# A change to a kernel

A Trainium2 kernel in raw Bass. Each change is traced through the code before it is run; then its result is given, and at the end why.

## The inputs

From the reference program:

~~~python
D_MODEL = 1024
BATCH = 1
SEQ = 256
DEPTH = 2
CHUNK = 64
Q_BLOCK = 128
HEAD_DIM = 64
A_HEADS = 4
B_HEADS = 8
C_HEADS = 8
IDX_HEADS = 4
IDX_DIM = 64
TOPK_MAX = 256
N_BRANCHES = 3
D_FF = 4 * D_MODEL
PLE_DIM = 256
ROPE_THETA = 10000.0
EPS = 1e-6
A_QK = A_HEADS * 2 * HEAD_DIM
A_V = A_HEADS * 2 * HEAD_DIM
A_WIDTH = A_V
B_WIDTH = B_HEADS * HEAD_DIM
C_WIDTH = C_HEADS * HEAD_DIM
IN_SPLITS = (A_QK, A_QK, A_V, B_WIDTH, B_WIDTH, B_WIDTH, C_WIDTH, C_WIDTH, C_WIDTH,
             IDX_HEADS * IDX_DIM, IDX_DIM, IDX_HEADS, N_BRANCHES * D_MODEL)
W_IN_COLS = (2 * A_QK + A_V + 3 * B_WIDTH + 3 * C_WIDTH + IDX_HEADS * IDX_DIM + IDX_DIM
             + IDX_HEADS + N_BRANCHES * D_MODEL)
RET_HEADS = 4
RET_DK = 128
RET_DV = 256
RET_QK = RET_HEADS * RET_DK
RET_V = RET_HEADS * RET_DV
ROPE_BASE = 10000.0
HG_HEADS = 8
HG_DK = 128
HG_DV = 128
HG_K = HG_HEADS * HG_DK
HG_V = HG_HEADS * HG_DV
HG_BLOCK = 16
SWA_HQ = 16
SWA_HKV = 4
SWA_HD = 64
SWA_WINDOW = 128
def setup_inputs(seed=0):
    out = dict(first_inputs(seed))
    for name, value in second_inputs(seed + 1).items():
        if name != "x":
            out[name + "_2"] = value
    return out
def setup_inputs(seed=0):
    import zlib
    import numpy as np
    out = dict(_drawn_inputs(seed))
    spreads = {}
    factors = {'c_q_norm': 4.73,
     'c_k_norm': 4.968,
     'ple_norm': 4.416,
     'hgrn_norm_g_2': 24.697,
     'swa_sinks_2': 31.155}
    for name, (base, spread) in spreads.items():
        noise = np.random.default_rng([zlib.crc32(name.encode()), seed]).standard_normal(out[name].shape)
        drawn = base * np.exp(spread * noise) if base else spread * noise
        out[name] = __import__('jax').numpy.asarray(drawn.astype(out[name].dtype))
    for name, factor in factors.items():
        out[name] = (out[name] * factor).astype(out[name].dtype)
    return out
~~~

## The kernel

This version passes the check below. Parts that the changes do not touch are left out, as marked.

~~~python
import math
from contextlib import ExitStack
import numpy as np
import concourse.bass as bass
from concourse import mybir
F32 = mybir.dt.float32
F32R = mybir.dt.float32r
I32 = mybir.dt.int32
ALU = mybir.AluOpType
ACT = mybir.ActivationFunctionType
AX = mybir.AxisListType.X
P = 128
S = 256
T = S // P
D = 1024
KD = D // P
HD = 64
CH = 64
NB = 512
RAW = 4
SPLIT = 3
KT = 4
TILE = KT * NB
DEPTH = 2
# ... lines 25 to 27 left out
HG_PAIR = 2 * HG_BLOCK
# ... lines 29 to 31 left out
N_EXPERTS = 8
# ... lines 33 to 76 left out
    at, n = {}, 0
    for name, a in parts.items():
        at[name] = (n, a.shape[1])
# ... lines 80 to 87 left out
def column_tiles(name, layer, rows, c0, n, role="block", block=None):
# ... lines 89 to 103 left out
            new = list(column_tiles(up, layer, KD, c, w, "up", j))
        last = late_up and j == len(blocks) - 1
# ... lines 106 to 112 left out
def block_to_turn(tiles, n):
    if n + 1 < len(tiles) and tiles[n + 1].get("before_down") and tiles[n + 1]["k"] == 0:
        return next(tile for tile in tiles if tile.get("behind_up"))
    if n + 1 < len(tiles) and tiles[n + 1].get("behind_up"):
        return None
    late = n >= 1 and tiles[n - 1]["block"] == tiles[n]["block"]
    if tiles[n]["role"] == "down" and tiles[n]["first"] and late:
        return tiles[n]
    if n + 1 < len(tiles) and tiles[n + 1]["role"] == "down" and tiles[n + 1]["first"]:
        if tiles[n + 1]["block"] != tiles[n]["block"]:
            return tiles[n + 1]
    return None
def in_two_rows(part):
    part["tiles"][0:2] = [dict(part["tiles"][0], row=k * P, rows=2, k=k, last=k == KD - 2) for k in range(0, KD, 2)]
    part["beside"] = {n + 2 if n > 1 else n: step for n, step in part["beside"].items()}
    return part
def product(use, name, of_layer, c0, n, rows=KD, **kw):
# ... lines 130 to 133 left out
def by_tokens(banks=None):
# ... lines 135 to 137 left out
def schedule():
    out = []
    ALL = [0, 1, 2, 3]
    def add(kind, **kw):
        out.append(dict(kind=kind, **kw))
# ... lines 143 to 147 left out
    for l in range(DEPTH):
# ... lines 149 to 174 left out
        products(product("merge", "w_br_c", l, 0, D, rows=4, lhs="YC", gate="G", first_branch=False, given=yc, source=True,
                         turns={1: [(merged, [0, 1], 3)]}),
                 product("resid", "w_out", l, 0, D, lhs="HT", alpha=1.0, turned=merged, source=True,
                         turns={0: [(merged, [2, 3], 3)], 3: [(x, [0, 1], 0)]}))
        xp = turned("X", "HT", gain=("ple_norm", l), banks=[0, 1, 6, 7])
        up_down = list(ffn_tiles(None, "w_up", "w_down", l, [(c, NB) for c in range(0, 4 * D, NB)], False))
        add("mlp", use="relu2", norm=True, scaled=True, tiles=up_down, alpha=1.0, source=True, turned=x, ple=l,
            turns={0: [(x, [2, 3], 2)], len(up_down) - 1: [(xp, [0, 1], 2)]})
# ... lines 183 to 190 left out
    for l in range(DEPTH):
        x = by_tokens() if l else turned("X", "HT")
        products(product("copy", "w_in_2", l, 0, 3072, lhs="HT", first=0, layer=l, turned=x,
                         turns={} if l else {0: [(x, [0, 1], 0), (x, [2, 3], 2)]},
# ... lines 195 to 217 left out
        products(product("merge", "swa_w_out_2", l, 0, D, lhs="YS", gate="GS", first_branch=False, given=ys, source=True,
                         turns={3: [(merged, [0, 1], 0)]}),
                 product("resid", "w_o_2", l, 0, D, lhs="HT", alpha=ALPHA, layer=l, turned=merged, load=2 * l + 1,
                         turns={0: [(merged, [2, 3], 3)]}, beside={2: "ln_stats"}), token_end=2 * l + 1, router_next=l % 2 == 1)
# ... lines 222 to 234 left out
def build(nc, a, out, const_at):
    stages = schedule()
    with ExitStack() as ctx:
        def sb(name, shape, dt=F32):
            return ctx.enter_context(nc.sbuf_tensor(name, [P] + shape, dt))
        def sem(name):
            return ctx.enter_context(nc.semaphore(name))
# ... lines 242 to 245 left out
        X = sb("x_residual", [T, D])
        HT = [sb(f"h_transposed_{part}", [KD, S], F32R) for part in ("high", "low")]
        YT = [sb(f"y_transposed_{part}", [KD, S], F32R) for part in ("high", "low")]
        RTR = sb("router_high_low", [KD, 2 * N_EXPERTS], F32R)
        at_projected = nc.sbuf_base
        PR = sb("projected", [T, 4992])
# ... lines 252 to 258 left out
        PT = sb("weights_transposed", [2, 384])
# ... lines 260 to 263 left out
        RSTD = sb("rsqrt", [32])
# ... lines 265 to 268 left out
        at = [0, 6 * KD, 6 * KD + DEPTH * 5 * HD, 6 * KD + DEPTH * (5 * HD + P), 6 * KD + DEPTH * (5 * HD + P + 16)]
# ... lines 270 to 291 left out
        PS = ctx.enter_context(nc.psum_tensor("banks", [P, 8, NB], F32))
# ... lines 293 to 298 left out
        buf = dict(X=X, HT=HT, PLE=PLE, YT=YT, P=PR, GB=GB, YH=YH, G=G, GS=GS, MERGED=MERGED, S0=S0, S1=S1, S2=S2)
# ... lines 300 to 304 left out
        LOGF = [y.rearrange("p k s -> p (k s)").rearrange("p (t d) -> p t d", t=T) for y in YT]
        operand = dict(HT=[x.rearrange("p k (t c) -> p k t c", t=T) for x in HT],
                       YT=[x.rearrange("p k (t c) -> p k t c", t=T) for x in YT],
# ... lines 308 to 313 left out
        SM = S2f[:, 0:768].rearrange("p (h k) -> p h k", h=2)
        KI = S2f[:, 1792:2048].rearrange("p (t d) -> p t d", t=T)
        IR = [b.rearrange("p (h k) -> p h k", h=2) for b in (S2f[:, 768:1536], S1f[:, 1024:1792])]
        IDXM = S1f[:, 1536:1920]
        IS, ISW, EQ, GT, EQT = (S2f[:, i * 384:(i + 1) * 384] for i in range(5))
        by_tile = lambda x: (x[:, 0:P], x[:, P:3 * P])
        SQ = sb("square_sums", [T])
# ... lines 321 to 326 stand in the diff
        STATE = S1f[:, 0:1024].rearrange("p (s v) -> p s v", s=8)
        HA = S1f[:, 1024:1536].rearrange("p (b t q) -> p b t q", b=2, t=T)
        QS = S1f[:, 1536:2048].rearrange("p (b q) -> p b q", b=2)
        LAMB = PR[:, 0, 1536:1536 + DEPTH * 4 * HD].rearrange("p (l i d) -> p l i d", l=DEPTH, i=4)
        HID = PRf[:, 0:2048].rearrange("p (b t c) -> p b t c", b=2, t=T)
        SG = PRf[:, 2048:4096].rearrange("p (b t c) -> p b t c", b=2, t=T)
        HIDT = [y.rearrange("p (b k) s -> p b k s", b=2) for y in YT]
# ... lines 334 to 339 left out
        XG = [[by_feature(h.rearrange("p k s -> p (k s)")[:, 0:1024]) for h in HT],
              [by_feature(QKT_R.rearrange("p a c -> p (a c)")), by_feature(YT[1].rearrange("p k s -> p (k s)")[:, 1024:2048])]]
        XROWS = [[PR_R[:, 0, 1024:2048], PR_R[:, 1, 3648:4672]], [X_R[:, t] for t in range(T)]]
        YE = [h.rearrange("p k s -> p (k s)")[:, 1024:2048].rearrange("p (b c) -> p b c", b=2) for h in HT]
# ... lines 344 to 351 left out
        low_ready = sem("weights_low_ready")
        tile_used = sem("tile_used")
        x_high = sem("transposed_high_ready")
# ... lines 355 to 403 left out
        silu_ready = sem("silu_ready")
        xsilu_ready = sem("expert_silu_ready")
        hid_high = sem("hidden_high_ready")
        hid_low = sem("hidden_low_ready")
        xh_high = sem("expert_hidden_high_ready")
        hidden_ready = sem("hidden_ready")
        hid_turned = sem("hidden_turned")
# ... lines 411 to 438 left out
        class Count:
            def __init__(self):
                self.n = {}
            def of(self, name):
                return self.n.get(name, 0)
            def add(self, name, k=1):
                self.n[name] = self.n.get(name, 0) + k
                return self.n[name]
        for n, st in enumerate(stages):
# ... lines 448 to 455 left out
        N_PAIRS = dict(A=4, C=4, W=8)
# ... lines 457 to 463 left out
        def plan_of(st):
            steps, (before, after), hold = steps_of(st), st["lead"], st.get("hold", 0)
            inner, N = steps[before + after:len(steps) - hold], N_PAIRS[st["use"]]
# ... lines 467 to 471 left out
            return next((n for n, tile in enumerate(p["tiles"]) if tile["last"] and "parts" not in p), 1)
        def second_block(p):
            return [tile for tile in p["tiles"] if tile["block"] == 1 and tile["last"]][0]
        def beside_of(p, n):
            return p.get("beside", {}).get(n, "").split(" + ") if n in p.get("beside", {}) else []
        J = D_EXP // NB
# ... lines 478 to 492 left out
        for st in stages:
# ... lines 494 to 499 left out
                for t, _, _ in turns_of(st, len(st["tiles"]) - 1):
# ... lines 501 to 509 left out
                    h += len(part["tiles"])
                for n, tile in enumerate(part["tiles"]):
# ... lines 512 to 518 left out
                    if tile["last"]:
# ... lines 520 to 538 left out
        def split_view(low, h, tile):
            if h < STATIC:
                return tile_view((WH, WL)[low], h % SPLIT, tile)
            buffer = (ring_high, ring_low)[low][(h - STATIC) % RING_SPLIT]
            return buffer[:, 0:tile["rows"] * tile["width"]].rearrange("p (k c) -> p k c", k=tile["rows"])
        def tile_view(buffer, slot, tile):
            return buffer[:, slot, 0:tile["rows"] * tile["width"]].rearrange("p (k c) -> p k c", k=tile["rows"])
        def raw_view(h, tile):
            buffer = raw[:, h % RAW] if h < STATIC else ring[(h - STATIC) % RING]
            return buffer[:, 0:tile["rows"] * tile["width"]].rearrange("p (k c) -> p k c", k=tile["rows"])
        def mlp_bank(st, tile):
            if st["use"] == "swiglu":
                return 2 * st["q"] if tile["role"] == "gate" else 2 * (1 - st["q"])
            return 2 * ((tile["block"] + st["q"]) % 2)
        def silus_before(stage):
            return sum(st["tiles"][-1]["block"] + 1 for st in stages if st["kind"] == "mlp" and st["h0"] < stage["h0"])
        static_tiles = [tile for st in stages if st["kind"] != "experts" for part in parts_of(st) for tile in part["tiles"]]
        seen = 0
        for st in stages:
# ... lines 558 to 560 left out
        block = ctx.enter_context(nc.Block())
# ... lines 562 to 578 left out
                        tile = st["tiles"][h % EXPERT]
# ... lines 580 to 595 left out
        def _(pe):
# ... lines 597 to 602 left out
                for k in range(part * tile["rows"] // parts, (part + 1) * tile["rows"] // parts):
                    begin, end = first and k == 0, last and k == tile["rows"] - 1
# ... lines 605 to 644 left out
                            tr = nc.tensor.transpose(PS[:, t["banks"][b], k * P:(k + 1) * P], X[:, b // 2, col:col + P], ident)
# ... lines 646 to 648 left out
                            tr = nc.tensor.transpose(PS[:, t["banks"][b], at:at + P],
                                                     buf[t["src"]][:, i, t["cols"][k]:t["cols"][k] + P], ident)
                    tr.then_inc(turned, 1)
                    turned_in[t["banks"][b]] = t["low"][b]
            def turn_in(st, t, banks):
                if st["kind"] == "index":
                    pe.wait_ge(qk_copied, c.of("qk"))
                elif t["source"] != "x":
                    enter(st["n"])
                turn_banks(t, banks)
# ... lines 659 to 666 left out
                tile, x = p["tiles"][n], operand[p["lhs"]]
# ... lines 668 to 675 left out
                tile_products(p["h0"] + n, tile, [PS[:, 2 * tile["pair"] + t, 0:tile["width"]] for t in range(T)],
                              lambda half, k, t: x[half][:, p.get("chunk", 0) + tile["k"] + k, t],
                              tile["k"] == 0, tile["last"], part=part, parts=parts, tokens=tokens, signal=signal)
# ... lines 679 to 691 left out
                parts = p["tiles"][n]["rows"] if at else 1
# ... lines 693 to 761 left out
            def pairs(st):
                use = st["use"]
                N = N_PAIRS[use]
# ... lines 765 to 852 left out
            def sticks(st):
# ... lines 854 to 862 left out
                for n in range(4):
# ... lines 864 to 872 left out
                    for h in range(2):
# ... lines 874 to 877 left out
                        mm = nc.tensor.matmul(PS[:, 5 + h, S:S + P], C("later"), lg[:, S:S + P], start=True, stop=True)
# ... lines 879 to 887 left out
            def retention(st):
# ... lines 889 to 899 left out
                for n in range(RET_HEADS):
# ... lines 901 to 911 left out
                    for t in range(T):
                        for kt in range(t + 1):
                            mm = nc.tensor.matmul(PS[:, 6 + n % 2, t * S:(t + 1) * S],
                                                  PT[:, n % 2, (kt + t) * P:(kt + t + 1) * P],
                                                  PR[:, kt, 1024 + n * S:1024 + (n + 1) * S], start=kt == 0, stop=kt == t)
                    mm.then_inc(ret_values, 1)
            def hgrn_scale(st):
                fill = steps_of(st)
                def sums(t):
                    if t:
                        pe.wait_ge(hg_sums_read, c.add("hg_sums"))
                    for bank, which in ((4, FROM_MIDDLE), (6, PAIR_LATER)):
                        for nb in range(2):
                            for half in range(2):
                                mm = nc.tensor.matmul(PS[:, bank + nb, :], which, LOGF[half][:, t, nb * NB:(nb + 1) * NB],
                                                      start=half == 0, stop=half == 1)
                    mm.then_inc(hg_sums, 1)
# ... lines 929 to 935 left out
                for n in range(HG_HEADS):
                    for t in range(T):
                        o = (n * T + t) * 8
                        mm = nc.tensor.matmul(PS[:, 4, o:o + 8], S0[:, t, n * P:(n + 1) * P], C("in_pair"),
                                              start=True, stop=True)
                mm.then_inc(hg_decay_full, 1)
# ... lines 942 to 944 left out
            def hgrn_heads(st):
                blocks = S // HG_PAIR
                per_tile = P // HG_PAIR
                def scores(n):
                    z = qk_turned_in()
                    c.add("hg_scores")
                    for t in range(T):
                        mm = nc.tensor.matmul(PS[:, 7, t * P:(t + 1) * P], z[:, S + t * P:S + (t + 1) * P],
                                              z[:, t * P:(t + 1) * P], start=True, stop=True)
                    mm.then_inc(hg_scores, 1)
                def keys_values(n):
# ... lines 956 to 958 left out
                    for g in range(blocks - 1):
                        t, r = g // per_tile, g % per_tile
                        rows = slice(HG_PAIR * r, HG_PAIR * (r + 1))
                        mm = nc.tensor.matmul(PS[:, 2 + r, t * P:(t + 1) * P], S2[rows, t, n * P:(n + 1) * P],
                                              PR[rows, t, 1024 + n * P:1024 + (n + 1) * P], start=True, stop=True,
                                              tile_position=(rows.start, 0))
                    mm.then_inc(kv_full, 1)
                def output(n):
# ... lines 967 to 971 left out
                    for t in range(T):
                        nc.tensor.matmul(PS[:, bank, t * P:(t + 1) * P], HA[:, n % 2, t, :],
                                         PR[:, t, 1024 + n * P:1024 + (n + 1) * P], start=t == 0, stop=True,
                                         skip_group_check=True)
                    for g in range(1, blocks):
# ... lines 977 to 979 left out
                        mm = nc.tensor.matmul(PS[HG_PAIR * r:HG_PAIR * (r + 1), bank, t * P:(t + 1) * P],
                                              QS[:, n % 2, g * HG_PAIR:(g + 1) * HG_PAIR], STATE[:, (k - 1) % 8],
                                              start=False, stop=True, tile_position=(0, HG_PAIR * r),
                                              skip_group_check=True)
                        mm.then_inc(state_used, 1)
                def start_head(n):
                    if c.of("hg_scores"):
                        pe.wait_ge(hg_masked, c.of("hg_scores"))
# ... lines 988 to 1003 left out
            def mlp(st):
                two = st["use"] == "swiglu"
                tiles = st["tiles"]
                n_blocks = tiles[-1]["block"] + 1
                def gate_by_token(n, tokens):
                    if n == 0 and tokens == [0]:
                        by_act, by_dve = st["free"][0]
                        pe.wait_ge(act_evac, by_act)
                        pe.wait_ge(dve_evac, by_dve)
                    bank, w = mlp_bank(st, tiles[n]), tiles[n]["width"]
# ... lines 1014 to 1019 stand in the diff
                    if "token_begin" in st and n < 2:
                        continue
                    j, w = tile["block"], tile["width"]
                    bank = mlp_bank(st, tile)
                    inner = turns_of(st, n)
                    for t, banks, part in inner:
# ... lines 1026 to 1032 stand in the diff
                        for i in range(turned_block["rows"]):
                            for t in range(T):
                                at = (i % 2) * S + t * P
                                tr = nc.tensor.transpose(PS[:, mlp_bank(st, dict(role="up", block=tb)) + i // 2, at:at + P],
                                                         HID[:, tb % 2, t, i * P:(i + 1) * P], ident)
                        tr.then_inc(hid_turned, 1)
                    if tile["role"] != "down":
                        if tile["k"] == 0:
# ... lines 1041 to 1048 stand in the diff
                                pe.wait_ge(dve_evac, by_dve)
                        out_of = [PS[:, bank + t, 0:w] for t in range(T)]
                        lhs = lambda part, k, t: HT[part][:, tile["k"] + k, t * P:(t + 1) * P]
                        first, last = tile["k"] == 0, tile["last"]
                    else:
                        if tile["first"]:
                            pe.wait_ge(hid_low, c.add("hid"))
                        out_of = [PS[:, 4 + 2 * t + tile["half"], :] for t in range(T)]
                        lhs = lambda part, k, t: HIDT[part][:, j % 2, k, t * P:(t + 1) * P]
                        first, last = j == 0, j == n_blocks - 1
                    if "token_end" in st and n >= len(tiles) - 2:
                        ends = ends + [(st["h0"] + n, tile, out_of, lhs, first, last)] if n == len(tiles) - 1 else [(st["h0"] + n, tile, out_of, lhs, first, last)]
                        if n == len(tiles) - 1:
# ... lines 1062 to 1067 stand in the diff
                        for t, banks, at in inner:
                            if at == part and at:
                                turn_in(st, t, banks)
                        tile_products(st["h0"] + n, tile, out_of, lhs, first, last, part=part, parts=parts)
            def route(st):
                for t in range(T):
                    turn_banks(st["turned"], [2 * t, 2 * t + 1])
# ... lines 1075 to 1078 left out
                    for k in range(KD):
                        wait_low(st["turned"]["low"][2 * t + k // 4])
                        for xp in range(2):
                            mm = nc.tensor.matmul(PS[:, t, 0:16], HT[xp][:, k, t * P:(t + 1) * P], RTR[:, k, :],
                                                  start=k == 0 and xp == 0, stop=k == KD - 1 and xp == 1)
                mm.then_inc(pe_to_dve, 1)
# ... lines 1085 to 1092 left out
            def experts(st):
                pe.drain().then_inc(choice_turned, 1)
                keep_busy(6, 2)
                def gather(q, kk, bank=5):
                    if not kk:
                        pe.wait_ge(choice_ready, q + 1)
                    elif bank == 5:
                        pe.wait_ge(gathered_read, q * 4 + kk)
                    for k in range(2):
                        f = kk * 2 + k
                        for part in range(2):
                            for t in range(T):
                                mm = nc.tensor.matmul(PS[:, bank, k * S:(k + 1) * S], XROWS[part][t][:, f * P:(f + 1) * P],
                                                      CHOICE[:, t].rearrange("p e s -> p (e s)"), start=part == 0 and t == 0,
                                                      stop=part == 1 and t == T - 1)
                    mm.then_inc(gathered, 1)
# ... lines 1109 to 1114 left out
                def spread(m, last, at, s, bank=5):
                    if bank == 5:
                        pe.wait_ge(spread_read, m * 4 + at + 1)
# ... lines 1118 to 1124 left out
                with pe.Fori(0, passes) as i:
# ... lines 1126 to 1129 left out
                    for e in range(N_EXPERTS):
                        m = i * N_EXPERTS + e
                        for n, tile in enumerate(st["tiles"]):
                            h = STATIC + e * EXPERT + n
                            j = tile["block"]
# ... lines 1135 to 1151 left out
                            turned_block = block_to_turn(st["tiles"], n)
# ... lines 1153 to 1159 left out
                            if tile["role"] != "down":
                                if tile["k"] == 0:
                                    pe.wait_ge(xh_ready, m * J + j + 1)
                                bank = par if tile["role"] == "gate" else 2 + par
# ... lines 1164 to 1183 left out
        def _(act):
# ... lines 1185 to 1223 left out
            def token_scaled(st, out_, in_, func, by=RX, scale=1.0):
                if not st.get("scaled"):
                    return nc.scalar.activation(out_, in_, func, scale=scale)
                for t in range(T):
                    i = nc.scalar.activation(out_[:, t], in_[:, t], func, scale=by[:, t:t + 1])
                return i
# ... lines 1230 to 1286 left out
                    act.wait_ge(tile_used, st["h0"])
# ... lines 1288 to 1295 left out
                tile = p["tiles"][n]
                if not tile["last"] or p["use"] not in ("copy", "gate", "raw", "ple_gate"):
# ... lines 1298 to 1300 left out
                act.wait_ge(tile_used, p["h0"] + n + 1)
# ... lines 1302 to 1338 left out
            def pairs(st):
                use = st["use"]
                N = N_PAIRS[use]
# ... lines 1342 to 1354 left out
                for n in range(N):
# ... lines 1356 to 1373 left out
                    else:
# ... lines 1375 to 1379 left out
                        nc.scalar.activation(PT.rearrange("p h k -> p (h k)"), PS[:, 6:8].rearrange("p b c -> p (b c)")[:, 0:768],
                                             ACT.Copy).then_inc(probs_act, 1)
                    for p, i in shares[n]:
                        take(p, i)
                    if use == "A":
                        act.wait_ge(values_full, c.add("values"))
                        nc.scalar.activation(PR[:, :, n * P:(n + 1) * P], PS[:, 4, 0:S].rearrange("p (t d) -> p t d", t=T),
                                             ACT.Copy).then_inc(values_read, 1)
# ... lines 1388 to 1463 left out
            def hgrn_heads(st):
                def copy_keys_values(n):
                    m = c.add("kv")
                    act.wait_ge(kv_full, m)
                    if n > 1:
                        act.wait_ge(state_ready, c.of("state") + (n - 1) * 7)
                    nc.scalar.activation(KV[:, n % 2, 0:4], PS[:, 2:6, 0:P], ACT.Copy)
                    nc.scalar.activation(KV[:, n % 2, 4:7], PS[:, 2:5, P:2 * P], ACT.Copy).then_inc(kv_copied, 1)
                def take_output(n):
                    act.wait_ge(state_used, c.of("state") + (n + 1) * 7)
                    nc.scalar.activation(YH[:, :, n * P:(n + 1) * P],
                                         PS[:, 6, 0:S].rearrange("p (t d) -> p t d", t=T),
                                         ACT.Copy).then_inc(hg_out_read, 1)
# ... lines 1477 to 1492 left out
            def mlp(st):
                two = st["use"] == "swiglu"
                if "token_begin" in st:
                    copy_turned(st["token_begin"], [0, 1])
                    split_to(st["h0"] + SPLIT)
                    copy_turned(st["token_begin"], [2, 3])
# ... lines 1499 to 1509 stand in the diff
                    split_to(h + SPLIT)
                    enter(st)
                    turns(st, n, [True])
                    if n == 0 and "load" in st:
                        load_rows(st["load"])
                    if n == 0 and "ple" in st:
                        act.dma_start(PLE, a["p"][st["ple"], 0].rearrange("(t p) d -> p t d", p=P)).then_inc(ple_in, 16)
                    norm_squares(st, n)
                    norm_wait(st, n)
                    if tile["role"] == "gate" and tile["last"]:
                        act.wait_ge(tile_used, h + 1)
                        bank = mlp_bank(st, tile)
                        nc.scalar.activation(SG[:, j % 2, :, 0:w], PS[:, bank:bank + 2, 0:w], ACT.Silu).then_inc(silu_ready, 1)
# ... lines 1523 to 1530 stand in the diff
                high_part(STATIC, st["expert_tiles"][0])
                def rows(t):
                    nc.scalar.activation(XROWS[0][t], X[:, t], ACT.Copy)
                    nc.scalar.activation(MERGED[:, t], X[:, t], ACT.Copy, scale=ALPHA).then_inc(rows_high, 1)
                copy_turned(st["turned"], [0, 1])
                rows(0)
                high_part(STATIC + 1, st["expert_tiles"][1])
                copy_turned(st["turned"], [2, 3])
                rows(1)
# ... lines 1540 to 1544 left out
            def experts(st):
                def gather(q, kk, bank=5):
                    act.wait_ge(gathered, q * 4 + kk + 1)
                    for e in range(2):
                        cp = nc.scalar.activation(XG[e][0][:, 2 * kk:2 * kk + 2],
                                                  PS[:, bank].rearrange("p (k e s) -> p e k s", k=2, e=2)[:, e], ACT.Copy)
                    cp.then_inc(gathered_high, 1)
                def copy_choice(q, half):
                    act.wait_ge(choice_turned, q + 2)
                    nc.scalar.activation(CHOICET[:, half].rearrange("p e t s -> p (e t s)"), PS[:, 5],
                                         ACT.Copy).then_inc(choice_copied, 1)
                act.wait_ge(passes_ready, 1)
                passes = act.value_load(NPASS[0:1, 0:1], min_val=1, max_val=T)
                with act.Fori(0, passes) as i:
                    for kk, bank in enumerate((5, 6, 7, 4)):
                        gather(i * PAIRS, kk, bank)
                    high_part(STATIC + 2, st["tiles"][2], (i * (PASS // RING), i * PASS))
                    for e in range(N_EXPERTS):
                        m = i * N_EXPERTS + e
                        for n, tile in enumerate(st["tiles"]):
                            h, j = e * EXPERT + n, tile["block"]
# ... lines 1566 to 1571 left out
                            turned_block = block_to_turn(st["tiles"], n)
                            if turned_block:
                                tb = turned_block["block"]
                                act.wait_ge(xh_turned, m * J + tb + 1)
                                nc.scalar.activation(HIDT2[0][:, (e * J + tb) % 2].rearrange("p k s -> p (k s)"),
                                                     PS[:, 4, :], ACT.Copy).then_inc(xh_high, 1)
                            ahead = h + RING_SPLIT - 1
                            if ahead < PASS + 2:
                                high_part(STATIC + ahead, st["tiles"][ahead % EXPERT], (i * (PASS // RING), i * PASS))
                            if tile["role"] == "gate" and tile["last"]:
                                act.wait_ge(tile_used, i * PASS + STATIC + h + 1)
                                nc.scalar.activation(SG2[:, par], PS[:, par], ACT.Silu).then_inc(xsilu_ready, 1)
                        for half in range(2):
                            act.wait_ge(tile_used, i * PASS + STATIC + (e + 1) * EXPERT - 1 + half)
                            nc.scalar.activation(YE[0][:, half], PS[:, 6 + half], ACT.Copy).then_inc(down_high, 1)
# ... lines 1587 to 1595 left out
        def _(dve):
# ... lines 1597 to 1599 left out
            def low_part(h, tile, done=0):
                dve.wait_ge(high_ready, h + 1 + done)
                v.tensor_tensor(split_view(1, h, tile), raw_view(h, tile),
                                split_view(0, h, tile).bitcast(F32), ALU.subtract).then_inc(low_ready, 1)
# ... lines 1604 to 1651 left out
            def angles():
# ... lines 1653 to 1661 left out
                for dst, turn_, shift in ((SIN, 0.0, 0.0), (COS, 0.25, math.pi / 2)):
# ... lines 1663 to 1667 left out
                    v.tensor_scalar(n1, n1, MAGIC, None, ALU.subtract)
# ... lines 1669 to 1684 left out
            def tables():
                dve.wait_ge(act_to_dve, c.add("act_to_dve"))
                for l in range(DEPTH):
                    v.tensor_tensor(LAM[:, l, 0:1], LAME[:, l, 1:2], LAME[:, l, 0:1], ALU.subtract)
                dve.drain()
                for l in range(DEPTH):
                    v.tensor_scalar(LAM[:, l, 1:2], LAM[:, l, 0:1], -(0.8 - 0.6 * math.exp(-0.3 * l)), None, ALU.add)
            def norm_scale(st, n):
                if st.get("norm") and n == 0:
                    dve.wait_ge(squares, c.add("squares"))
                    v.tensor_copy(STAT[:, 0:T], SQ[:])
                    rsqrt(T, D)
# ... lines 1697 to 1702 stand in the diff
                flat = lambda x, b: x[:, 2 * b:2 * b + 2].rearrange("p k s -> p (k s)")
                for b in banks:
                    bank = t["banks"][b]
                    dve.wait_ge(x_high, t["low"][b])
                    if "tokens" in t:
                        part = lambda x: x[:, 4 * (b % 2):4 * (b % 2) + 4, b // 2 * P:(b // 2 + 1) * P]
                        v.tensor_tensor(part(low), PS[:, bank].rearrange("p (k c) -> p k c", k=4), part(high).bitcast(F32),
                                        ALU.subtract).then_inc(x_low, 1)
                    elif t["half"]:
                        v.scalar_tensor_tensor(out=flat(low, b), in0=PS[:, bank], scalar=0.5, in1=flat(high, b).bitcast(F32),
                                               op0=ALU.mult, op1=ALU.subtract).then_inc(x_low, 1)
                    elif t["gain"] is None:
                        v.tensor_tensor(flat(low, b), PS[:, bank], flat(high, b).bitcast(F32),
                                        ALU.subtract).then_inc(x_low, 1)
                    else:
                        for k in (2 * b, 2 * b + 1):
                            i = v.scalar_tensor_tensor(out=low[:, k], in0=PS[:, bank, (k % 2) * S:(k % 2 + 1) * S],
                                                       scalar=gain_col(t["gain"], k), in1=high[:, k].bitcast(F32),
                                                       op0=ALU.mult, op1=ALU.subtract)
                        i.then_inc(x_low, 1)
            def low_given(g, n, col):
                high, low = (x[:, g["first"] + n] for x in operand[g["dst"]])
                dve.wait_ge(x_high, g["low"][n])
                v.tensor_tensor(low, PS[:, 7, col:col + S].rearrange("p (t c) -> p t c", t=T), high.bitcast(F32),
                                ALU.subtract).then_inc(x_low, 1)
# ... lines 1728 to 1732 left out
            def turns(p, n, inside):
                for t, banks, _ in turns_of(p, n, inside):
                    low_turned(t, banks)
# ... lines 1736 to 1747 left out
            def take(p, n):
                tile, use = p["tiles"][n], p["use"]
                if not tile["last"] or use in ("gate", "raw"):
# ... lines 1751 to 1759 left out
                dve.wait_ge(tile_used, p["h0"] + n + 1)
# ... lines 1761 to 1779 left out
                    v.scalar_tensor_tensor(out=X[:, :, cs], in0=X[:, :, cs], scalar=p["alpha"], in1=ps,
                                           op0=ALU.mult, op1=ALU.add).then_inc(dve_evac, 1)
                    if p.get("source"):
                        dve.drain().then_inc(source_ready, 1)
            def add_gated(p, read_by_act):
                cols = slice(p.get("first", 0), p.get("first", 0) + NB)
# ... lines 1786 to 1794 left out
            def product(st):
# ... lines 1796 to 1802 left out
                if "token_end" in st:
                    p, n = steps[-1]
                    tile = p["tiles"][n]
                    cols = slice(tile["block"] * NB, (tile["block"] + 1) * NB)
                    def add(t):
                        if t == 0:
                            dve.wait_ge(token_full, c.add("token", 2))
                        else:
                            dve.wait_ge(tile_used, p["h0"] + n + 1)
                        i = v.scalar_tensor_tensor(out=X[:, t, cols], in0=X[:, t, cols], scalar=p["alpha"],
                                                   in1=PS[:, 2 * tile["pair"] + t], op0=ALU.mult, op1=ALU.add)
                        if t == 1:
                            i.then_inc(dve_evac, 1)
                        stats(t, 1)
# ... lines 1817 to 1820 left out
            def router_parts():
                high, low = RTR[:, :, 0:N_EXPERTS], RTR[:, :, N_EXPERTS:]
# ... lines 1823 to 1886 left out
                    dve.wait_ge(act_evac, st["tiles"][0]["free"][0])
# ... lines 1888 to 1899 left out
                        dve.wait_ge(act_evac, st["tiles"][3]["evacs"][0])
# ... lines 1901 to 2025 left out
            def pairs(st):
                use = st["use"]
                N = N_PAIRS[use]
# ... lines 2029 to 2227 left out
            def centre_token(t):
# ... lines 2229 to 2232 left out
                for cols in (slice(0, NB), slice(NB, D)):
                    v.scalar_tensor_tensor(out=X[:, t, cols], in0=X[:, t, cols], scalar=RSTD[:, t:t + 1],
                                           in1=S2[:, 1, cols], op0=ALU.mult, op1=ALU.add).then_inc(source_ready, 1)
# ... lines 2236 to 2251 left out
            def layer_norm(n, low_first=None):
# ... lines 2253 to 2268 left out
                def scale(t, cols):
                    return v.scalar_tensor_tensor(out=X[:, t, cols], in0=X[:, t, cols], scalar=RSTD[:, t:t + 1],
                                                  in1=S2[:, 1, cols], op0=ALU.mult, op1=ALU.add)
                left, right = slice(0, NB), slice(NB, D)
                if final:
                    centre(slice(0, D))
                    dve.wait_ge(rsqrt_ready, len(rsqrts))
                    dve.drain()
                    for t in range(T):
                        scale(t, slice(0, D)).then_inc(out_ready, 1)
# ... lines 2279 to 2289 left out
            def mlp(st):
                two = st["use"] == "swiglu"
                if "token_begin" in st:
                    layer_norm_second(st["token_begin"], lambda: split_to(st["h0"] + SPLIT - 1))
                def add_token(t):
                    for k in range(2):
                        cols = slice(k * NB, (k + 1) * NB)
                        if t == 0:
                            dve.wait_ge(token_full, c.add("token"))
                        else:
                            dve.wait_ge(tile_used, st["h0"] + len(st["tiles"]) - 1 + k)
                        v.scalar_tensor_tensor(out=X[:, t, cols], in0=X[:, t, cols], scalar=st["alpha"],
                                               in1=PS[:, 4 + 2 * t + k], op0=ALU.mult, op1=ALU.add)
                        stats(t, k)
                def add_half(k):
# ... lines 2305 to 2312 stand in the diff
                    if n == len(st["tiles"]) - 1 and "token_end" in st:
                        layer_norm_first(st["token_end"], add_token)
                        break
                    if n == len(st["tiles"]) - 1:
                        add_half(0)
                    if n or "ln" not in st:
# ... lines 2319 to 2325 stand in the diff
                        flat = lambda x: x[:, tb % 2, 0:k].rearrange("p k s -> p (k s)")
                        dve.wait_ge(hid_high, c.add("hid"))
                        v.tensor_tensor(flat(HIDT[1]), PS[:, from_bank:from_bank + 2].rearrange("p b c -> p (b c)")[:, 0:k * S],
                                        flat(HIDT[0]).bitcast(F32), ALU.subtract).then_inc(hid_low, 1)
                    split_to(h + SPLIT)
# ... lines 2331 to 2342 stand in the diff
                    add_half(1)
            def route(st):
                L = ROUTE[:, :, 0, 0:8]
                layer_norm_second(st["token_begin"], lambda: None)
                enter(st)
                def low_rows(t):
                    dve.wait_ge(rows_high, t + 1)
                    v.tensor_tensor(XROWS[1][t], X[:, t], XROWS[0][t].bitcast(F32), ALU.subtract).then_inc(rows_low, 1)
# ... lines 2351 to 2356 left out
                for t in range(T):
                    sq = lambda x: x.rearrange("p (a b) -> p a b", a=8)
                    other = ROUTE[:, t, 0, 0:8].unsqueeze(1).broadcast_to([P, 8, 8])
                    own = ROUTE[:, t, 0, 0:8].unsqueeze(2).broadcast_to([P, 8, 8])
                    v.tensor_tensor(sq(RT[:, 0, t]), other, own, ALU.is_gt)
                    v.tensor_tensor(sq(RT[:, 1, t]), other, own, ALU.is_equal)
                dve.drain()
                for t in range(T):
                    v.tensor_tensor(RT[:, 1, t], RT[:, 1, t], C("tie_first"), ALU.mult)
                    v.tensor_scalar(ROUTE[:, t, 2, 0:8], ROUTE[:, t, 0, 0:8], MV[:, t, 0:1], None, ALU.subtract)
# ... lines 2367 to 2384 left out
            def experts(st):
# ... lines 2386 to 2388 left out
                def choose(m, q):
                    dve.wait_ge(choice_turned, q + 1)
                    for e in range(2):
                        at = (m + e) % (T * N_EXPERTS)
# ... lines 2393 to 2409 left out
                def gather(q, kk, bank=5):
                    dve.wait_ge(gathered_high, q * 4 + kk + 1)
                    for e in range(2):
                        low = v.tensor_tensor(XG[e][1][:, 2 * kk:2 * kk + 2],
                                              PS[:, bank].rearrange("p (k e s) -> p e k s", k=2, e=2)[:, e],
                                              XG[e][0][:, 2 * kk:2 * kk + 2].bitcast(F32), ALU.subtract)
                    low.then_inc(gathered_read, 1)
                def spread(m, at, s, bank=5):
                    dve.wait_ge(spread_full, m * 4 + at + 1)
                    acc = MERGED[:, s // 2, s % 2 * NB:(s % 2 + 1) * NB]
                    last = (m + T * N_EXPERTS - 1) % (T * N_EXPERTS)
# ... lines 2421 to 2425 left out
                with dve.Fori(0, passes) as i:
                    gather(i * PAIRS, 0, bank=5)
                    gather(i * PAIRS, 1, bank=6)
                    low_part(STATIC + 1, st["tiles"][1], i * PASS)
                    gather(i * PAIRS, 2, bank=7)
                    gather(i * PAIRS, 3, bank=4)
                    low_part(STATIC + 2, st["tiles"][2], i * PASS)
                    for e in range(N_EXPERTS):
                        m = i * N_EXPERTS + e
                        for n, tile in enumerate(st["tiles"]):
                            h, j = e * EXPERT + n, tile["block"]
# ... lines 2437 to 2441 left out
                            turned_block = block_to_turn(st["tiles"], n)
                            if turned_block:
                                tb = turned_block["block"]
                                flat = lambda x: x[:, (e * J + tb) % 2].rearrange("p k s -> p (k s)")
                                dve.wait_ge(xh_high, m * J + tb + 1)
                                v.tensor_tensor(flat(HIDT2[1]), PS[:, 4, :], flat(HIDT2[0]).bitcast(F32),
                                                ALU.subtract).then_inc(xh_copied, 1)
                            ahead = h + RING_SPLIT - 1
                            if ahead < PASS + 1:
                                low_part(STATIC + ahead, st["tiles"][ahead % EXPERT], i * PASS)
                            if tile["role"] == "up" and tile["last"]:
                                dve.wait_ge(xsilu_ready, m * J + j + 1)
                                dve.wait_ge(tile_used, i * PASS + STATIC + h + 1)
# ... lines 2455 to 2503 left out
~~~

## The check

Each version is built for the chip and then run in the instruction-level simulator with its race detector on. The run must end, and the outputs must be finite and agree with the reference within bounds. A version can fail by a data race, a semaphore race, a deadlock, NaN or inf, wrong values, a read of memory that it has not written, or a refusal by the build. The simulator fills memory that was never written with NaN and refuses most reads of bytes that still belong to an earlier tile.

## Change 1, to the kernel above

~~~diff
--- before.py
+++ after.py
@@ -321,6 +321,7 @@
         RX = sb("token_scale", [T])
         RXH = sb("half_token_scale", [T])
         RXQ = sb("query_token_scale", [T])
+        RX2 = sb("token_scale_squared", [T])
         ROUTE = PRf[:, 6464:6592].rearrange("p (t i e) -> p t i e", t=T, i=4)
         ROUTER = PRf[:, 6400:6464].rearrange("p (k e) -> p k e", k=KD)
         RT = PRf[:, 6144:6400].rearrange("p (i t e) -> p i t e", i=2, t=T)
@@ -1014,6 +1015,23 @@
                     tile_products(st["h0"] + n, tiles[n], [PS[:, bank + t, 0:w] for t in range(T)],
                                   lambda part, k, t: HT[part][:, tiles[n]["k"] + k, t * P:(t + 1) * P],
                                   tiles[n]["k"] == 0, tiles[n]["last"], tokens=tokens)
+                def up_products(n, inner):
+                    tile, h = tiles[n], st["h0"] + n
+                    pe.wait_ge(low_ready, h + 1)
+                    high, low = split_view(0, h, tile), split_view(1, h, tile)
+                    for k in range(tile["rows"]):
+                        for t, banks, at in inner:
+                            if at == k and at:
+                                turn_in(st, t, banks)
+                        for f in range(KT):
+                            out_ = PS[:, mlp_bank(st, tile) + f // 2, (f % 2) * S:(f % 2 + 1) * S]
+                            columns = slice(f * P, (f + 1) * P)
+                            x_high, x_low_ = (HT[i][:, tile["k"] + k] for i in range(2))
+                            begin, end = tile["k"] + k == 0 and f % 2 == 0, tile["last"] and k == tile["rows"] - 1
+                            nc.tensor.matmul(out_, high[:, k, columns], x_high, start=begin, stop=False, skip_group_check=True)
+                            nc.tensor.matmul(out_, low[:, k, columns], x_high, start=False, stop=False, skip_group_check=True)
+                            mm = nc.tensor.matmul(out_, high[:, k, columns], x_low_, start=False, stop=end, skip_group_check=True)
+                    mm.then_inc(tile_used, 1)
                 if "token_begin" in st:
                     begin_by_tokens(st["token_begin"], tiles[0:2], gate_by_token)
                 for n, tile in enumerate(tiles):
@@ -1026,7 +1044,7 @@
                         if part == 0:
                             turn_in(st, t, banks)
                     wait_operand(st, tile)
-                    turned_block = block_to_turn(tiles, n)
+                    turned_block = block_to_turn(tiles, n) if two else None
                     if turned_block:
                         tb = turned_block["block"]
                         pe.wait_ge(hidden_ready, c.add("hidden"))
@@ -1041,8 +1059,10 @@
                             if tile["role"] == "gate":
                                 if j >= 1:
                                     pe.wait_ge(silu_ready, silus_before(st) + j)
-                            elif j >= (1 if two else 2):
+                            elif two and j >= 1:
                                 pe.wait_ge(hid_low, c.of("hid") + tile.get("before_down", False))
+                            elif not two and j >= 2:
+                                pe.wait_ge(silu_ready, silus_before(st) + j - 1)
                             if j == 0 or (j == 1 and not two):
                                 by_act, by_dve = st["free"][j if not two else tile["role"] == "up"]
                                 pe.wait_ge(act_evac, by_act)
@@ -1062,6 +1082,9 @@
                             for t in range(T):
                                 for end in ends:
                                     tile_products(*end, tokens=[t], signal=t == 0)
+                        continue
+                    if not two and tile["role"] == "up":
+                        up_products(n, inner)
                         continue
                     parts = tile["rows"] if any(part for _, _, part in inner) else 1
                     for part in range(parts):
@@ -1499,11 +1522,12 @@
                 for n, tile in enumerate(st["tiles"]):
                     h, j, w = st["h0"] + n, tile["block"], tile["width"]
                     turns(st, n, [False])
-                    turned_block = block_to_turn(st["tiles"], n)
+                    turned_block = block_to_turn(st["tiles"], n) if two else None
                     if turned_block:
                         k, tb = turned_block["rows"], turned_block["block"]
                         bank = mlp_bank(st, dict(role="up", block=tb))
-                        act.wait_ge(hid_turned, c.add("hid"))
+                        c.add("hid")
+                        act.wait_ge(hid_turned, c.add("turns"))
                         nc.scalar.activation(HIDT[0][:, tb % 2, 0:k].rearrange("p k s -> p (k s)"),
                                              PS[:, bank:bank + 2].rearrange("p b c -> p (b c)")[:, 0:k * S],
                                              ACT.Copy).then_inc(hid_high, 1)
@@ -1523,8 +1547,19 @@
                     if not two and tile["role"] == "up" and tile["last"]:
                         act.wait_ge(tile_used, h + 1)
                         bank = mlp_bank(st, tile)
-                        token_scaled(st, SG[:, j % 2], PS[:, bank:bank + 2],
-                                     ACT.Relu).then_inc(silu_ready, 1)
+                        flat = lambda x: x[:, j % 2].rearrange("p k s -> p (k s)")
+                        nc.scalar.activation(flat(SG), PS[:, bank:bank + 2].rearrange("p b c -> p (b c)"),
+                                             ACT.Relu).then_inc(silu_ready, 1)
+                        if j >= 2:
+                            act.wait_ge(hid_low, c.of("hid") + j - 1)
+                        act.drain()
+                        nc.scalar.activation(flat(HID), flat(SG), ACT.Square)
+                        act.drain()
+                        if j >= 2:
+                            act.wait_ge(tile_used, h - 4)
+                        nc.scalar.activation(flat(HIDT[0]), flat(HID), ACT.Copy).then_inc(hid_high, 1)
+                if not two:
+                    c.add("hid", st["tiles"][-1]["block"] + 1)
                 split_to(st["h0"] + len(st["tiles"]) + SPLIT - 1)
             def route(st):
                 act.dma_start(ROUTER, a["moe_router_2"][0].rearrange("(k p) e -> p k e", p=P)).then_inc(router_in, 16)
@@ -1697,6 +1732,7 @@
                     v.tensor_copy(RX[:], RSTD[:, 0:T])
                     v.tensor_scalar(RXH[:], RSTD[:, 0:T], 0.5, None, ALU.mult)
                     v.tensor_scalar(RXQ[:], RSTD[:, 0:T], SCALE, None, ALU.mult)
+                    v.tensor_tensor(RX2[:], RSTD[:, 0:T], RSTD[:, 0:T], ALU.mult)
                     dve.drain().then_inc(scale_ready, 1)
             def low_turned(t, banks):
                 high, low = buf[t["dst"]]
@@ -2305,8 +2341,8 @@
                     cols = slice(k * NB, (k + 1) * NB)
                     dve.wait_ge(tile_used, st["h0"] + len(st["tiles"]) - 1 + k)
                     for t in range(T):
-                        v.scalar_tensor_tensor(out=X[:, t, cols], in0=X[:, t, cols], scalar=st["alpha"],
-                                               in1=PS[:, 4 + 2 * t + k], op0=ALU.mult, op1=ALU.add)
+                        v.scalar_tensor_tensor(out=X[:, t, cols], in0=PS[:, 4 + 2 * t + k], scalar=RX2[:, t:t + 1],
+                                               in1=X[:, t, cols], op0=ALU.mult, op1=ALU.add)
                     if st.get("source"):
                         dve.drain().then_inc(source_ready, 1)
                 for n, tile in enumerate(st["tiles"]):
@@ -2319,7 +2355,7 @@
                         turns(st, n, [False])
                     h, j, w = st["h0"] + n, tile["block"], tile["width"]
                     bank = mlp_bank(st, tile)
-                    turned_block = block_to_turn(st["tiles"], n)
+                    turned_block = block_to_turn(st["tiles"], n) if two else None
                     if turned_block:
                         k, tb = turned_block["rows"], turned_block["block"]
                         from_bank = mlp_bank(st, dict(role="up", block=tb))
@@ -2331,12 +2367,15 @@
                     enter(st)
                     turns(st, n, [True])
                     norm_scale(st, n)
-                    if tile["role"] == "up" and tile["last"]:
+                    if not two and tile["role"] == "up" and tile["last"]:
+                        flat = lambda x: x[:, j % 2].rearrange("p k s -> p (k s)")
+                        c.add("silu")
+                        dve.wait_ge(hid_high, c.add("hid"))
+                        v.tensor_tensor(flat(HIDT[1]), flat(HID), flat(HIDT[0]).bitcast(F32), ALU.subtract).then_inc(hid_low, 1)
+                    if two and tile["role"] == "up" and tile["last"]:
                         dve.wait_ge(silu_ready, c.add("silu"))
-                        other = SG[:, j % 2, :, 0:w]
-                        if two:
-                            dve.wait_ge(tile_used, h + 1)
-                            other = PS[:, bank:bank + 2, 0:w]
+                        dve.wait_ge(tile_used, h + 1)
+                        other = PS[:, bank:bank + 2, 0:w]
                         v.tensor_tensor(HID[:, j % 2, :, 0:w], SG[:, j % 2, :, 0:w], other, ALU.mult).then_inc(hidden_ready, 1)
                 if "token_end" not in st:
                     split_to(st["h0"] + len(st["tiles"]) + SPLIT - 1)
~~~

### Trace

1. The diff, in order.
   - Allocation: new `RX2`, `[P, 2]` fp32, 8 bytes per partition.
   - PE: new `up_products`. It writes the up block transposed (features on partitions, tokens on the free axis) into banks `mlp_bank` and `mlp_bank + 1`, four 256-column groups, and increments `tile_used`.
   - PE: `block_to_turn` is disabled when `not two`, which removes the transposes, the `hidden_ready` wait and the `hid_turned` increments. For `j >= 2` the bank-reuse wait becomes `silu_ready`.
   - PE: relu2 up tiles go to `up_products`, then `continue`.
   - ACT: the turn copy is gated by `two`, and a count `"turns"` is split from `"hid"`. Relu now lacks the token scale. Square goes into `HID`, then Copy into `HIDT[0]`, incrementing `hid_high`.
   - DVE: `RX2` is written in `norm_scale`. `add_half` uses `RX2` in place of `alpha`. The low part becomes `HID - HIDT[0]`, incrementing `hid_low`.

2. Algebra. The old path took relu(r·u), squared it and multiplied by the down weights. With r positive, relu(r·u)² = r²·relu(u)², and r² is per token. The down output has tokens on partitions (`PS[:, 4 + 2 * t + k]`), so `RX2[:, t:t + 1]` is the right per-partition scalar. The dropped `alpha` is 1.0 in the printed relu2 stage. `RX2` is written before `dve.drain()` in `norm_scale` at n == 0, long before `add_half`. `RSTD` is read there just as the neighbouring `RXQ` line reads it. That closes.

3. Matmul shapes. `up_products` uses stationary `high[:, k, columns]` (K=128, M=128) and moving `HT[i][:, k]` (N=256). The output is features on partitions by 256 tokens, at bank `b + f // 2`, columns `(f % 2) * S`. HIDT[part] is viewed `p (b k) s -> p b k s` with b=2, k=4, s=256, so HIDT[j % 2][f] holds feature f·128+p by token. Flat PS over two banks is f·256+s, which matches. SG is `p (b t c)` of 2048 columns: b=2, t=2, c=512. The flat of `x[:, j % 2]` is 1024, in order f·256+s. Down reads `HIDT[part][:, j % 2, k, t * P:(t + 1) * P]` as before, so the layout agrees there.

4. The ACT Copy writes `flat(HIDT[0])`, where the ACT lambda is `x[:, j % 2].rearrange("p k s -> p (k s)")`. HID and SG index to `[P, 2, 512]`, and HIDT[0] to `[P, 4, 256]`. All give 1024 columns. The product is fp32 into float32r, the same type as the old turn copy.

5. Accumulation flags. For f=0 and f=2 at k=0, `start=True` clears the written bits of the whole bank. f=1 and f=3 use start False on the first k. The Trainium skill's PSUM page says a matmul without the first flag overwrites where the bit is clear, and a first-flag matmul clears the bank's bits. f=0 runs before f=1 in the same k, so f=1 finds clear bits in its columns and overwrites. Only one start occurs per bank per block, since `tile["k"] + k == 0` holds once. `stop` falls on the last k of the last tile. `skip_group_check=True` is given on all three calls. This is sound.

6. Tile rows. Does every up tile have `KT` feature groups? `ffn_tiles` is given `(c, NB)` blocks, so width is 512 and four groups of 128 cover it. With KD=8 and KT=4 rows, each up block has two tiles, at k=0 and k=4.

7. Waits dropped from `tile_products`. `up_products` waits `low_ready >= h + 1`. The low part is the subtraction of high from raw, so it follows high. Is x's low part waited for? `wait_operand(st, tile)` stays ahead of it in the loop. For inner turns with `at == k and at`, `turn_in` runs inside the k loop. In the first tile `turns={0: [(x, [2, 3], 2)]}` issues transposes at k=2; banks 2, 3 of the turned x feed HT rows 4 to 7. Tile 0 uses rows 0 to 3, so it does not read them. At the last tile, a down tile, the old path is kept.

8. Does the old path wait per k for HT high and low beyond `wait_operand`? Those lines are left out, but `wait_operand` is called on the same tile either way.

9. PE bank reuse, j=2. Banks are `2 * ((block + q) % 2)`, so block 2 reuses block 0's banks. PE waits `silu_ready >= silus_before + j - 1`, which is 1 for j=2: block 0's Relu finished reading PSUM. That Relu is now the only PSUM reader. For j=7 it is 6, covering block 5. Closed. `xp` turns at the last tile use the first two entries of its bank list; their guard lies in left-out source waits. Block 6's and 7's Relu have finished by the time their down tiles run, since the PE passed `hid_low` for them.

10. Counts of `hid_low` on PE. `c.add("hid")` sits in the down branch once per block at `tile["first"]`, unchanged, 8 per relu2 stage. DVE increments `hid_low` once per block. For swiglu the turn path still does so. ACT: for relu2, `c.add("hid", 8)` comes after the loop, and `c.of("hid") + j - 1` uses the count before it. `hid_turned` is now incremented only by swiglu, and ACT waits on `"turns"`, its own count. The PE `"hidden"` count is added only in the turned block; `hidden_ready` is incremented only when `two`. DVE adds `"silu"` per relu2 block, matching ACT's `silu_ready` increments. `hid_high`: one per block, and DVE adds one.

11. ACT on block j ≥ 2: HID[j % 2] was read by DVE in block j−2's subtraction. The wait `hid_low >= base + j - 1` means j−1 subtractions are done, that is blocks 0 to j−2. That covers HID's reuse. SG[j % 2] is overwritten by Relu; its last reader is Square of j−2 on ACT, followed by a drain, so it is finished.

12. HIDT[0][j % 2] is read by the down tiles of block j−2. The wait is `tile_used >= h - 4`, h being the last up tile of block j. What order do tiles take? The flag `late_up` is False in `ffn_tiles(..., False)`, and the loop inserts `up` of a later block before the current block's down: up0 up0 | up1 up1 down0 down0 | up2 up2 down1 down1 | ... The old waits fit this: `j >= 2` there needed only `c.of("hid")` for down. Positions: up0 0,1; up1 2,3; down0 4,5; up2 6,7; down1 8,9; up3 10,11. For j=2, h = h0+7, and `tile_used >= h0 + 3` means tiles 0 to 2 are finished.

13. Is that too low, as down0 at 4,5 needs `tile_used >= h0 + 6`, i.e. `h - 1`? In this order `h - 4` would leave down0 unordered. However `act.wait_ge(tile_used, h + 1)` opens the same ACT block already, and it covers every earlier tile in program order. With up2 last at h, all tiles before it, including down0, are complete. So `h - 4` is redundant in that order. If instead the order were up0 up1 up2 down0, the up2 wait would not cover down0, and `h - 4` would not either.

14. That alternative is testable: the old PE wait for `j >= 2` is `hid_low >= c.of("hid")`, where `hid` counts downs begun. With up2 before down0, `c.of("hid")` would be zero beyond base and would guard nothing, while bank 0 still needed its turned copy. So down0 precedes up2 and the wait is met. The value `h - 4` fits an order in which down0 ends at h − 5, and in both cases `h + 1` dominates.

15. HIDT[1][j % 2] is written by DVE after `hid_high`, which ACT raises after those waits, so down of j−2 is finished. Correct transitively. DVE reads HID after the same `hid_high`, and ACT drains after the Square, so the data is visible.

16. At j < 2, HIDT aliases `YT`, and HID and SG alias `PRf`. Who used them before this stage? The merge products read `YT` as `lhs="YT"` operands, and PR as `lhs="YC"` ones. Formerly DVE wrote HID and ACT wrote `HIDT[0]` after PE's transposes. Now ACT writes HID and HIDT after `tile_used >= h + 1`, so PE readers are past. DVE readers of `PRf` and YT: ACT's path starts from PE tiles whose operand HT low parts come from DVE through `x_low`, after its queue's earlier work. The old SG write by ACT into PRf relied on the same chain.

17. Deadlock check. DVE at block j, last up tile, waits `hid_high`, which needs ACT's `tile_used >= h + 1` and `hid_low` of j−2. PE's up tile h needs `low_ready >= h + 1`, supplied by `split_to(h + SPLIT)` run ahead on DVE and ACT before the wait. ACT waiting at tile h has issued high parts through h+2. PE down0 needs `hid_low` 1, which DVE raises at tile 1. No cycle appears.

18. A down tile in the last trip: j=7, two down tiles; `add_half(0)` at the last tile waits `tile_used >= h0 + len - 1`. X is read and written in place, with in0 PSUM and in1 SBUF: one PSUM tensor input, plus an SBUF pointer scalar. Legal.

19. Precision: activation magnitudes are unscaled by r, so relu(u)² scales by 1/r². fp32 exponents carry that, and the high and low split is relative. Rounding stays comparable.

20. Weighing. No fault is found. The riskiest access is ACT's write of `HIDT[0][j % 2]` against the down products of block j−2, closed by `act.wait_ge(tile_used, h + 1)` with the tile order. The left-out lines of `ffn_tiles` and `wait_operand` keep some doubt. The forecast is that it passes.

Verdict before the run: it passes the check (chance of passing: 73 in 100).

### Result

The version passed the check. It also gave the right result on a Trainium2 chip.

## Why change 1 passed

A near version deadlocked:

~~~text
DeadlockException: Deadlock detected!
simulate(): machine quiescent with 19 timeline(s) still parked — deadlock:
  core 0 I-10298: parked on SemWait { wait: SyncWait { sync_type: semaphore, id: 164, ant_name: Some("hidden_low_ready"), wait_mode: sem_ge_imm, wait_value: Some(17), wait_reg: None }, receive_overhead_ns: 12 }
  core 0 I-21332: parked on SemWait { wait: SyncWait { sync_type: semaphore, id: 167, ant_name: Some("hidden_turned"), wait_mode: sem_ge_imm, wait_value: Some(17), wait_reg: None }, receive_overhead_ns: 8 }
[cut]
~~~

From that version to this one:

~~~diff
--- before.py
+++ after.py
@@ -1527,5 +1527,6 @@
                         k, tb = turned_block["rows"], turned_block["block"]
                         bank = mlp_bank(st, dict(role="up", block=tb))
-                        act.wait_ge(hid_turned, c.add("hid"))
+                        c.add("hid")
+                        act.wait_ge(hid_turned, c.add("turns"))
                         nc.scalar.activation(HIDT[0][:, tb % 2, 0:k].rearrange("p k s -> p (k s)"),
                                              PS[:, bank:bank + 2].rearrange("p b c -> p (b c)")[:, 0:k * S],
~~~

ACT's count is the easiest place to break. PE runs `block_to_turn(tiles, n) if two else None`, so only swiglu blocks reach `tr.then_inc(hid_turned, 1)`, while `hid_low` still rises once per block in both uses. The relu2 ACT path ends with `c.add("hid", st["tiles"][-1]["block"] + 1)`, which is 8 per stage (4096 / 512). With `DEPTH = 2`, "hid" is 16 when the first swiglu block is turned.

The near version waited `act.wait_ge(hid_turned, c.add("hid"))`, that is 17, on a semaphore that had received no relu2 increments. The message shows `hidden_turned` parked at 17. It also shows `hidden_low_ready` parked at 17: likely PE's down tile, waiting for the low part that follows ACT's unissued copy and its `hid_high`. The printed fix adds to "hid" separately and waits on `c.add("turns")`, whose first value is 1, the value that `hid_turned` reaches at its first increment.

The rule comes from the code: a wait's running count must advance only where its semaphore is incremented. The kernel before change 1 could share one count, because every block was turned.

`HIDT[0]` reuse is held by `act.wait_ge(tile_used, h + 1)`, given the tile order that step 12 infers: the Trainium skill states that matmuls complete in program order. `X` gets the right scale because `RX2` holds the square of `RSTD`, and `norm_scale` drains DVE after writing it, before `add_half` reads it on the same engine.

The trace in hindsight. Step 10 decided it: it separates `hid_turned`, raised only by swiglu, from "hid", which grows by 8 per relu2 stage, and finds ACT waiting on "turns". The near run confirms that arithmetic, 2 × 8 + 1 = 17. Step 20 names a different riskiest access, `HIDT[0][j % 2]`, though its closing wait is sound. Steps 8 and 16 rest on left-out waits; steps 6, 7 and 12 infer tile layout, turn layout or order from left-out helpers. The result settles their doubts for the paths that were run.

To carry over. When a change stops one use of a shared stage from raising a semaphore, check on every engine that the count passed to its waits skips that use too, and follow the count into the next stage of the other use.
